# A change to a kernel

A Trainium2 kernel in raw Bass. Each change is traced through the code before it is run; then its result is given, and at the end why.

## The inputs

From the reference program:

~~~python
D_MODEL = 1024
BATCH = 1
SEQ = 512
DEPTH = 1
N_META = 16
BLOCK = 128
LEAD = BLOCK
FOX_HD = 64
FOX_HEADS = D_MODEL // FOX_HD
FOX_W = FOX_HEADS * FOX_HD
RET_HEADS = 4
RET_DK = D_MODEL // (2 * RET_HEADS)
RET_DV = 2 * RET_DK
RET_QK = RET_HEADS * RET_DK
RET_V = RET_HEADS * RET_DV
D_FF = ((8 * D_MODEL // 3 + 127) // 128) * 128
IN_SIZES = (FOX_W, FOX_W, FOX_W, FOX_HEADS, RET_QK, RET_QK, RET_V, RET_V, D_MODEL, D_MODEL)
N_IN = sum(IN_SIZES)
IN_SPLITS = [int(s) for s in np.cumsum(IN_SIZES)[:-1]]
EPS = 1e-6
GN_EPS = 1e-5
ROPE_BASE = 10000.0
FORGET_BIAS_INIT = 3.0
NEG = -1e30
_first_inputs = first_inputs
_narrow_inputs = first_inputs
CHUNK = 64
EPS_2 = 1e-5
N_BRANCH = 2
GMLP_BLOCK = 128
GMLP_WIDTH = 1024
GMLP_GROUPS = 8
GMLP_GDIM = GMLP_WIDTH // GMLP_GROUPS
SSM_INNER = 2 * D_MODEL
SSM_HEAD_DIM = 64
SSM_HEADS = SSM_INNER // SSM_HEAD_DIM
SSM_GROUPS = 4
SSM_HPG = SSM_HEADS // SSM_GROUPS
SSM_STATE = 128
SSM_CONV = 4
SSM_CHUNK = CHUNK
def setup_inputs(seed=0):
    out = dict(first_inputs(seed))
    for name, value in second_inputs(seed + 1).items():
        if name != "x":
            out[name + "_2"] = value
    for name, value in third_inputs(seed + 2).items():
        if name != "x":
            out[name + "_3"] = value
    return out
def setup_inputs(seed=0):
    import zlib
    import numpy as np
    out = dict(_drawn_inputs(seed))
    spreads = {}
    factors = {}
    for name, (base, spread) in spreads.items():
        noise = np.random.default_rng([zlib.crc32(name.encode()), seed]).standard_normal(out[name].shape)
        drawn = base * np.exp(spread * noise) if base else spread * noise
        out[name] = jnp.asarray(drawn.astype(out[name].dtype))
    for name, factor in factors.items():
        out[name] = (out[name] * factor).astype(out[name].dtype)
    return out
~~~

## The kernel

This version passes the check below. Parts that the changes do not touch are left out, as marked.

~~~python
from contextlib import ExitStack
import numpy as np
import concourse.bass as bass
from concourse import mybir
F32 = mybir.dt.float32
ALU = mybir.AluOpType
ACT = mybir.ActivationFunctionType
AX = mybir.AxisListType
P = 128
T = 512
META = 16
TM = T + META
HALF = TM // 2
NT = T // P
# ... lines 15 to 55 left out
    def wait(self, n=None):
        self.eng.wait_ge(*self.sem(self.n if n is None else n))
# ... lines 58 to 129 left out
        self.ident, self.ones, self.head_ones, self.causal = (self.sb(ctx, name, P) for name in ("identity", "ones", "head_ones", "causal_mask"))
# ... lines 131 to 134 left out
        self.work = self.sb(ctx, "work", WORK)
        self.x_landed = [self.sems.take(16) for _ in range(KD)]
        self.gain_landed, self.tables_landed, self.constants = self.sems.take(16), self.sems.take(16 * 4), self.sems.take(1)
    def bank(self, b, width=T, rows=P, at=0):
        return self.ps[0:rows, b * T + at:b * T + at + width]
    def wide(self, b, width, rows=P):
        return self.bank(b, rows=rows) if width == T else self.ps[0:rows, b * T:(b + 2) * T].rearrange("p (h n) -> p h n", n=T)[:, :, 0:HALF]
# ... lines 142 to 146 left out
    def __init__(self, K, X, U, gain, eps, made, width=T, bank=6):
        self.K, self.X, self.U, self.gain, self.eps, self.made, self.width, self.first_bank = K, X, U, gain, eps, made, width, bank
# ... lines 149 to 155 left out
        self.scaled = take(KD)
# ... lines 157 to 174 left out
        act.activation(self.u(c), self.x(c), ACT.Copy, scale=self.gain(c)).then_inc(self.unscaled.h, 1)
# ... lines 176 to 195 left out
        K, own = self.K, self.K.own_act.of(act)
        r = self.r() if self.width == T else split(self.r())
        act.wait_ge(*self.summed(1))
        own(act.activation(r, K.wide(self.first_bank, self.width), ACT.Ln, scale=1.0 / D, bias=K.eps[self.eps][:, :]))
        own.wait()
        act.activation(r, r, ACT.Exp, scale=-0.5).then_inc(self.rooted.h, 1)
# ... lines 202 to 206 left out
        self.squared, self.added, self.summed, self.rooted, self.scaled = take(KD), take(KD - 3), take(1), take(1), take(KD)
# ... lines 208 to 214 left out
        act.activation(self.u(c), self.x(c), ACT.Copy, scale=self.gain(c)).then_inc(self.unscaled.h, 1)
# ... lines 216 to 244 left out
        self.squared, self.added, self.summed, self.rooted, self.scaled = take(KD), take(KD - 3), take(2), take(3), take(KD)
# ... lines 246 to 251 left out
        K = self.K
# ... lines 253 to 259 left out
        act.activation(self.second_square(c), self.x(c), ACT.Square, scale=self.gain(c)).then_inc(self.squared.h, 1)
        if c == 0:
            act.wait_ge(*self.gained(1))
        act.activation(self.u(c), self.x(c), ACT.Copy, scale=self.K.gains[:, c:c + 1]).then_inc(self.unscaled.h, 1)
# ... lines 264 to 283 left out
        K, own, r, second = self.K, self.K.own_act.of(act), self.first_r, self.second_r
        act.wait_ge(*self.summed(1))
        own(act.activation(r, K.bank(6), ACT.Ln, scale=1.0 / D, bias=K.eps[self.eps][:, :]))
        own.wait()
        act.activation(second, r, ACT.Exp, scale=-1.0).then_inc(self.rooted.h, 1)
        act.wait_ge(*self.rooted(1))
        act.activation(r, r, ACT.Exp, scale=-0.5).then_inc(self.rooted.h, 1)
        act.wait_ge(*self.weighed(1))
        own(act.activation(second, second, ACT.Ln, scale=1.0 / D, bias=K.eps[self.second_eps][:, :]))
        own.wait()
        act.activation(second, second, ACT.Exp, scale=-0.5).then_inc(self.rooted.h, 1)
    def scale_dve(self, dve, done):
        K, own, first, second = self.K, self.K.own_dve.of(dve), self.first_r, self.second_r
# ... lines 297 to 309 left out
    def __init__(self, K, X, U, up, down, norm, width=T, conv=None, out=None):
        self.K, self.X, self.U, self.up, self.down, self.norm, self.width, self.conv, self.out = K, X, U, up, down, norm, width, conv, out
# ... lines 312 to 316 left out
        self.one, self.three, self.five, self.copied = (take(self.jobs) for _ in range(4))
# ... lines 318 to 324 left out
    def work(self, at, width=None):
# ... lines 326 to 348 left out
        K = self.K
# ... lines 350 to 366 left out
        K, own = self.K, self.K.own_pool.of(pool)
# ... lines 368 to 382 left out
        own = self.K.own_pool.of(pool)
# ... lines 384 to 406 left out
        K, norm, up = self.K, self.norm, self.up
# ... lines 408 to 425 left out
        K, up = self.K, plan is self.up
# ... lines 427 to 546 left out
        K, norm = self.K, self.norm
# ... lines 548 to 575 left out
        own = self.K.own_dve.of(dve)
# ... lines 577 to 591 left out
        K, own = self.K, self.K.own_dve.of(dve)
# ... lines 593 to 600 left out
        before = [own(dve.tensor_scalar(acc[ct], raw[ct], weight[ct][0], vector(K, name_b)(channel[ct]), ALU.mult, ALU.add))
                  for ct in range(2)]
# ... lines 603 to 617 left out
        own, at, up = self.K.own_dve.of(dve), 2 * c * TM, self.up.groups
# ... lines 619 to 633 left out
class Arena:
# ... lines 635 to 643 left out
    def blocks(self, at, count, stride, width, rows=slice(0, P)):
        flat = self.buf[rows, at - at % stride:at - at % stride + count * stride]
        return flat.rearrange("p (x n) -> p x n", n=stride)[:, :, at % stride:at % stride + width]
    def strided(self, at, *dims, rows=slice(0, P)):
        return bass.AP(self.buf, rows.start * self.width + at, [[self.width, rows.stop - rows.start]] + [list(n) for n in dims])
# ... lines 649 to 652 left out
def same(ap, count):
    return ap.unsqueeze(1).to_broadcast([ap.shape[0], count, ap.shape[1]])
# ... lines 655 to 661 left out
        self.buf, self.pitch, self.start, self.stride, self.work, self.sums = buf, pitch, start, stride, work, sums
# ... lines 663 to 696 left out
    def __init__(self, K, plans, banks, sums_at, parts_at, made=None, after=None, by_token=()):
        self.K, self.banks, self.sums_at, self.parts_at, self.made = K, banks, sums_at, parts_at, made
        self.after, self.by_token = after, by_token
# ... lines 700 to 703 left out
        self.one, self.copied, self.three, self.read_three, self.five, self.read_five = (take(n) for _ in range(6))
# ... lines 705 to 717 left out
    def bank(self, x):
        return by(self.K.bank(self.banks[x]), self.H)
# ... lines 720 to 728 left out
        K, own = self.K, self.K.own_pool.of(pool)
# ... lines 730 to 747 left out
        K, own = self.K, self.K.own_pool.of(pool)
# ... lines 749 to 795 left out
        K = self.K
# ... lines 797 to 847 left out
        own = self.K.own_dve.of(dve)
# ... lines 849 to 864 left out
        own, p = self.K.own_dve.of(dve), self.parts_at
# ... lines 866 to 881 left out
        own, first, H = self.K.own_dve.of(dve), tile * TM, self.H
# ... lines 883 to 896 left out
RET_HEADS = 4
RET_DK = 128
RET_DV = 256
PAIR_UNITS = 2 * NT
# ... lines 901 to 905 left out
JOB = 28
RET_SIDE = len(LATE) * JOB // (4 * RET_HEADS)
class FirstMixer:
    def __init__(self, K, d, tables, X, U, plans, scratch, norm):
        self.K, self.d, self.tables, self.X, self.U, self.plans, self.scratch, self.norm = K, d, tables, X, U, plans, scratch, norm
# ... lines 911 to 917 left out
        work, at = K.work, lambda start: lambda i, p: start + i * 2 * T + p * HALF_BANK
# ... lines 919 to 926 left out
        A = self.A = Arena(self.K.work, WORK)
# ... lines 928 to 938 left out
        self.meta_min, self.total = A.put(2 * PAIR_UNITS), A.put(2 * PAIR_UNITS)
# ... lines 940 to 946 left out
        self.kz, self.qx, self.st = self.L, self.L + T, self.L + 2 * T
# ... lines 948 to 957 left out
        K = self.K
# ... lines 959 to 970 left out
        A, S, tb = self.A, self.s, self.tables
# ... lines 972 to 978 left out
        A, S, tb = self.A, self.s, self.tables
# ... lines 980 to 1018 left out
        A, S, U = self.A, self.s, self.U
# ... lines 1020 to 1040 left out
        own, side, outs = self.K.own_pool.of(pool), self.side, self.outs
# ... lines 1042 to 1074 left out
        A, S = self.A, self.s
# ... lines 1076 to 1082 left out
        S = self.s
# ... lines 1084 to 1094 left out
        for _ in side:
# ... lines 1096 to 1099 left out
        K, plan = self.K, self.plans["fox_f"]
# ... lines 1101 to 1111 left out
        K, A, S = self.K, self.A, self.s
# ... lines 1113 to 1115 left out
        pe.matmul(K.bank(2, rows=NSA_HEADS), A(self.bucket, NSA_HEADS, rows), A(self.hot + part * T, T, rows), start=True, stop=True)\
          .then_inc(S["line_made"].h, 1)
    def bias_line_dve(self, dve, part):
        K, A, S = self.K, self.A, self.s
# ... lines 1120 to 1122 left out
        K, A, S = self.K, self.A, self.s
# ... lines 1124 to 1137 left out
        K, S, U, plan = self.K, self.s, self.U, self.plans["fox_k"]
# ... lines 1139 to 1160 left out
        K, S = self.K, self.s
# ... lines 1162 to 1168 left out
        K, A, S = self.K, self.A, self.s
# ... lines 1170 to 1175 left out
        S = self.s
# ... lines 1177 to 1212 left out
    def units(self):
        return [(p, h, i) for p in range(FOX_PAIRS) for i in reversed(range(NT)) for h in range(2)]
# ... lines 1215 to 1219 left out
    def attention_pe(self, pe, side):
        K, A, S = self.K, self.A, self.s
        units = self.units()
# ... lines 1223 to 1266 left out
    def scores_pe(self, pe, s):
        K, A, S = self.K, self.A, self.s
        p, _, i = self.units()[s]
# ... lines 1270 to 1300 left out
    def turn_y_pe(self, pe, p):
        K, A, S = self.K, self.A, self.s
        pe.wait_ge(*S["tails"](p + 1))
        pe.wait_ge(*S["meta_copied"](p + 1))
        for t in range(NT):
            last = pe.transpose(K.bank(5, P, P, t * P), A(self.q + p * T + t * P, P), K.ident[:, :])
        last.then_inc(S["y_turned"].h, 1)
# ... lines 1308 to 1535 left out
    def attention_act(self, act):
        K, A, S = self.K, self.A, self.s
        units = self.units()
# ... lines 1539 to 1715 left out
    def attention_dve(self, dve, own):
        K, A, S = self.K, self.A, self.s
        units = self.units()
# ... lines 1719 to 1726 left out
        for s in range(n + 8):
            p, rel = s // PAIR_UNITS, s % PAIR_UNITS
            if s < n:
                _, h, i = units[s]
# ... lines 1731 to 1776 left out
    def total_dve(self, dve, own, p):
        A, S = self.A, self.s
        total = A(self.total + (p % 2) * PAIR_UNITS, PAIR_UNITS)
# ... lines 1780 to 1787 left out
    def tail_dve(self, dve, p):
        A, S = self.A, self.s
        dve.wait_ge(*S["weighed_all"](p + 1))
        dve.tensor_tensor(by(A(self.q + p * T, T), 64), by(self.pair_bank(p), 64),
                          spread(A(self.total + (p % 2) * PAIR_UNITS, PAIR_UNITS), 64), ALU.mult).then_inc(S["tails"].h, 1)
# ... lines 1793 to 1807 left out
    def retention_dve(self, dve, own):
# ... lines 1809 to 1812 left out
        R = [A(self.R + c * RET_DV, RET_DV) for c in range(NT)]
        for h in range(RET_HEADS):
# ... lines 1815 to 1817 left out
            dve.tensor_tensor(by(A(self.st, T), P), by(K.bank(1), P), same(A(self.decay + h * P, P), NT), ALU.mult).then_inc(S["decayed"].h, 1)
# ... lines 1819 to 1821 left out
            for c in range(1, NT):
                own.wait()
                step = dve.scalar_tensor_tensor(out=R[c], in0=R[c - 1], scalar=A(self.zeta + RET_HEADS + h, 1),
# ... lines 1825 to 1827 left out
                else:
                    step.then_inc(S["stated"].h, 1)
# ... lines 1830 to 1910 left out
TILE = 16
class SecondMixer:
# ... lines 1913 to 2007 left out
    def spread_line(self, sp, j):
# ... lines 2009 to 2012 left out
        sp.dma_start(self.A(self.ab + (j % 2) * 2 * T, 2 * T), rows).then_inc(S["ab1" if j % 2 else "ab0"].h, 16)
# ... lines 2014 to 2028 left out
    def tile_pe(self, pe, place):
# ... lines 2030 to 2037 left out
        for kt in range(KD):
            if place == 0:
                pe.wait_ge(*self.norm.scaled(kt + 1))
# ... lines 2041 to 2063 left out
    def gmlp_first_pe(self, pe, m, p):
        if m in (1, 2, 5) and p == 0:
            pe.wait_ge(*self.was_read(len(self.tiles) - 3 + (1, 2, 5).index(m)))
# ... lines 2067 to 2074 left out
    def share(self, slot):
        total = (len(self.tiles) - self.first["xs"] - 2) * TILE + (len(self.gmlp.jobs) + 1) * JOB
# ... lines 2077 to 2137 left out
    def side_ready_pe(self, pe, name, m, p):
# ... lines 2139 to 2144 left out
        elif name == "w_proj_b":
            if m == 1:
                pe.wait_ge(*S["scaled"](2 * p + 2))
# ... lines 2148 to 2166 left out
    def group_pe(self, pe, g):
# ... lines 2168 to 2174 left out
        else:
            pe.wait_ge(*S["copied"](g - 1))
# ... lines 2177 to 2182 left out
    def turn_pe(self, pe, j):
# ... lines 2184 to 2187 left out
        else:
            pe.wait_ge(*S["copied"](SSM_GROUPS))
# ... lines 2190 to 2240 left out
    def gpsimd(self, pool):
# ... lines 2242 to 2245 left out
        pool.wait_ge(*self.norm.scaled(KD))
# ... lines 2247 to 2270 left out
        for n in range(2, len(D.slots)):
# ... lines 2272 to 2280 left out
            if 0 <= g < SSM_GROUPS:
                pool.wait_ge(*self.plans["w_proj_a"].done(3))
                pool.wait_ge(*S["scaled"](16))
# ... lines 2284 to 2304 left out
    def weight_pool(self, pool, j):
# ... lines 2306 to 2310 left out
        pool.tensor_tensor(seg, seg, same(A(self.cbm + (j // 4) * T, T), 2), ALU.mult).then_inc(S["weighted"].h, 1)
    def scalar(self, act):
# ... lines 2313 to 2327 left out
        for g in range(SSM_GROUPS):
# ... lines 2329 to 2331 left out
            act.activation(A(self.bt + g * T, T), K.bank(self.group_banks(g)[0]), ACT.Copy).then_inc(S["copied"].h, 1)
# ... lines 2333 to 2411 left out
    def decays_act(self, act, j):
# ... lines 2413 to 2416 left out
        act.activation(A(self.ab + at, 2 * T), A(self.ab + at, 2 * T), ACT.Exp).then_inc(S["aged_raw"].h, 1)
# ... lines 2418 to 2456 left out
    def group_root_act(self, act, own, g):
# ... lines 2458 to 2460 left out
        if g > 1:
            act.wait_ge(*S["scaled"](4 * (g - 1)))
# ... lines 2463 to 2612 left out
    def convolve_dve(self, dve, own, place):
# ... lines 2614 to 2619 left out
        for n in range(1, 4):
            own.wait()
            step = dve.scalar_tensor_tensor(out=acc[:, n:T], in0=bank[:, 0:T - n], scalar=tap[n], in1=acc[:, n:T], op0=ALU.mult, op1=ALU.add)
            if n < 3:
                own(step)
            else:
                step.then_inc(*self.read(place))
# ... lines 2627 to 2652 left out
    def aged_dve(self, dve, j):
# ... lines 2654 to 2656 left out
        dve.tensor_tensor(ce, ce, same(A(self.ct + (j // 4) * T, T), 2), ALU.mult).then_inc(S["aged"].h, 1)
# ... lines 2658 to 2681 left out
    def normalize_dve(self, dve, own, g):
        A, S = self.A, self.s
        vn = by(A(self.vn + (g % 2) * T, T), P)
# ... lines 2685 to 2690 left out
        dve.tensor_tensor(vn, vn, self.every_block(self.bias, g), ALU.add).then_inc(S["normed"].h, 1)
# ... lines 2692 to 2701 left out
    def scale_dve(self, dve, j):
# ... lines 2703 to 2705 left out
        for t in range(2 * j - 12, 2 * j - 10):
# ... lines 2707 to 2709 left out
            dve.scalar_tensor_tensor(out=y, in0=y, scalar=self.V("ssm_norm_w_2")(t), in1=A(self.r[g % 2], T), op0=ALU.mult, op1=ALU.mult)\
               .then_inc(S["scaled"].h, 1)
NSA_HEADS = 8
# ... lines 2713 to 2716 left out
CW = 32
# ... lines 2718 to 2723 left out
GATE_W = 3 * NSA_HEADS
RWKV_IN = 14
RWKV_TILES = 4
CHUNK = 64
CHUNKS = T // CHUNK
BLOCKS = 2 * NT
# ... lines 2730 to 2732 left out
class ThirdMixer:
# ... lines 2734 to 2780 left out
    def take_signals(self):
        K = self.K
        self.s = {name: K.sems.take(n) for name, n in dict(
            const_a=16 * 4, const_b=16 * 6, bias_landed=16 * P // LINES, lora_landed=16 * 2, scan_landed=16,
# ... lines 2785 to 2791 left out
            scored=64, scaled=64, probs=64, turned=64, copied=64, weighed=64, tails=8, y_turned=4, y_copied=4,
            c_scored=4, c_biased=4, c_probs=4, c_turned=4, c_copied=4, c_weighed=4, c_tail=4).items()}
# ... lines 2794 to 2800 stand in the diff
            mean=4, squared=4, var=4, inverse=4, lifted=4, logged=2, gate=4, gate_copied=4,
            scaled=4, shifted=4, out=4, out_even=4).items()}
        self.made = K.sems.take(KD)
    def early_sync(self, sp):
        A, S, d, tb = self.A, self.s, self.d, self.tables
        sp.wait_ge(*self.norm.made(KD))
        sp.dma_start(by(A(self.gw, KD * GATE_W), GATE_W),
                       d["w_in_3"][0].rearrange("(k p) n -> p k n", p=P)[:, :, 1280:1280 + GATE_W]).then_inc(S["const_a"].h, 16)
# ... lines 2809 to 2820 left out
    def sync(self, sp):
# ... lines 2822 to 2828 left out
        sp.wait_ge(*S["tails"](8))
        sp.dma_start(A(self.masks, 8 * HEAD), tb["chunk_masks"]).then_inc(S["scan_landed"].h, 16)
        sp.wait_ge(*Z["qt_ready"](4))
        sp.wait_ge(*Z["mt_copied"](4))
        sp.dma_start(A(self.g2, T), d["g2_3"][0]).then_inc(Z["g2_landed"].h, 16)
# ... lines 2834 to 2836 left out
    def gpsimd(self, pool):
# ... lines 2838 to 2856 left out
        for t in range(RWKV_TILES):
            bonus = A(self.bonus + t * T, T)
            pool.wait_ge(*S["bonus_copied"](t + 1))
            pool.wait_ge(*S["rw_ready"](RWKV_ORDER.index(8 + t) + 1))
# ... lines 2861 to 2913 left out
    def nsa_in_pe(self, pe):
# ... lines 2915 to 2926 left out
        for k in range(1, 3):
            plan.wait_full(pe, k)
            for t in range(NT):
                for kt in range(KD):
                    if k == 1 and t == 0:
                        pe.wait_ge(*self.norm.scaled(kt + 1))
# ... lines 2933 to 3032 left out
    def units(self):
        return [(i, jj, j, g, br) for i in range(NT) for jj in range(2) for j in (2 * jj, 2 * jj + 1)
                for g in range(NSA_GROUPS) for br in range(2)]
    def attention_pe(self, pe):
        K, A, S = self.K, self.A, self.s
        units = self.units()
# ... lines 3039 to 3043 left out
        for s in range(n + 3):
            if s < n:
                i, _, j, g, br = units[s]
                pe.wait_ge(*(S["scaled"](s - 1) if s > 1 else S["lora_read"](4)))
                pe.matmul(K.bank(s % 2, (i + 1) * P), A(self.q + j * T + i * P, P), A(self.ks + (2 * g + br) * T, (i + 1) * P),
                          start=True, stop=True).then_inc(S["scored"].h, 1)
            if 2 <= s < n + 2:
# ... lines 3051 to 3053 left out
                if u > 1:
                    pe.wait_ge(*S["copied"](u - 1))
                for t in range(i + 1):
                    last = pe.transpose(K.bank(2 + u % 2, P, P, t * P), A(self.L + (u % 3) * T + t * P, P), K.ident[:, :])
                last.then_inc(S["turned"].h, 1)
            if s >= 3:
                u = s - 3
                i, _, j, g, br = units[u]
                group = u // 8
                pe.wait_ge(*S["copied"](u + 1))
                if u % 8 == 0:
                    pe.wait_ge(*(S["tails"](group - 1) if group > 1 else S["rw_ready"](14)))
                wide = HEAD if u % 8 == 7 else P
                for t in range(i + 1):
                    last = pe.matmul(K.bank(4 + group % 2, wide, P, (u % 8) * HEAD), A(self.pt + (u % 2) * T + t * P, P),
# ... lines 3069 to 3079 stand in the diff
        if part == 0:
            pe.wait_ge(*(S["c_tail"](x) if x else S["rw_ready"](14)))
            for j in range(4):
                last = pe.matmul(K.bank(6, 2 * CW, P, j * 2 * CW), A(self.q + j * T + i * P, P), A(self.kc, 2 * CW), start=True, stop=True)
            last.then_inc(S["c_scored"].h, 1)
        elif part == 1:
            pe.wait_ge(*S["c_probs"](x + 1))
            for g in range(NSA_GROUPS):
                last = pe.transpose(K.bank(6, P, P, (2 + g) * P), A(self.lc + g * P, P), K.ident[:, :])
            last.then_inc(S["c_turned"].h, 1)
        else:
            pe.wait_ge(*S["c_copied"](x + 1))
            for g in range(NSA_GROUPS):
                last = pe.matmul(K.bank(6, 256, P, g * 256), A(self.ptc + g * P, P), A(self.vbd + g * 256, 256), start=True, stop=True)
            last.then_inc(S["c_weighed"].h, 1)
    def turn_y_pe(self, pe, x):
        K, A, S = self.K, self.A, self.s
        pe.wait_ge(*S["tails"](2 * x + 2))
        pe.wait_ge(*(S["y_copied"](x) if x else S["kk_rooted"](4)))
        for f in range(NT):
            last = pe.transpose(K.bank(7, P, P, f * P), A(self.yacc + x * T + f * P, P), K.ident[:, :])
        last.then_inc(S["y_turned"].h, 1)
    def scalar(self, act):
# ... lines 3103 to 3116 left out
        for br in range(2):
            for b in range(2):
# ... lines 3119 to 3123 left out
                act.activation(A.blocks(self.vv + at, 2, 2 * P, P), bank[:, :, P:2 * P], ACT.Copy).then_inc(S["kv_copied"].h, 1)
# ... lines 3125 to 3129 left out
        act.activation(A(self.gates, NT * GATE_W), K.bank(2, NT * GATE_W), ACT.Sigmoid).then_inc(S["gates_read"].h, 1)
# ... lines 3131 to 3204 left out
    def square_kk_act(self, act, t):
        S, f = self.s, self.feature_buffers(t)
        act.wait_ge(*S["rw_ready"](RWKV_ORDER.index(4 + t) + 1))
# ... lines 3208 to 3228 left out
    def attention_act(self, act):
        K, A, S = self.K, self.A, self.s
        units = self.units()
        n = len(units)
        for s in range(n + 2):
            if s >= 2:
# ... lines 3235 to 3239 left out
                act.activation(A(self.pt + (u % 2) * T, (i + 1) * P), K.bank(2 + u % 2, (i + 1) * P), ACT.Copy).then_inc(S["copied"].h, 1)
            if s < n:
                i = units[s][0]
                Ls = A(self.L + (s % 3) * T, (i + 1) * P)
                act.wait_ge(*S["scaled"](s + 1))
                act.activation(Ls, Ls, ACT.Exp, scale=-1.0, bias=A(self.stat_min + s, 1), accum_out=A(self.stat_sum + s, 1))\
                    .then_inc(S["probs"].h, 1)
            step, x = s % 16, s // 16
            if s < n and step == 5:
                act.wait_ge(*S["c_biased"](x + 1))
                seen = by(A(self.lc, 8 * CW), CW)[:, :, 0:8 * x + 7]
                act.activation(seen, seen, ACT.Exp, scale=-SCALE).then_inc(S["c_probs"].h, 1)
            if s < n and step == 8:
                act.wait_ge(*S["c_turned"](x + 1))
# ... lines 3254 to 3260 stand in the diff
        act.activation(A.blocks(self.mixed + x * P, NT, T, P), by(K.bank(7), P), ACT.Copy).then_inc(S["y_copied"].h, 1)
    def vector(self, dve):
# ... lines 3263 to 3346 left out
    def scale_compressed_dve(self, dve, own):
# ... lines 3348 to 3353 left out
        dve.tensor_scalar(by(twice, HEAD), same(x, 2), ms, None, ALU.mult).then_inc(S["kc_scaled"].h, 1)
# ... lines 3355 to 3388 left out
    def attention_dve(self, dve, own):
        K, A, S = self.K, self.A, self.s
        units = self.units()
        n = len(units)
        dve.wait_ge(*S["bias_landed"](16 * P // LINES))
        dve.wait_ge(*S["features"](4))
        for s in range(n + 3):
            if s < n:
                i, _, j, g, br = units[s]
# ... lines 3398 to 3401 left out
                dve.tensor_tensor_reduce(out=A(self.L + (s % 3) * T, w), in0=K.bank(s % 2, w),
                                         in1=A(self.bias + (g * 4 + j) * BIAS_W + (3 - i) * P, w), scale=SCALE, scalar=BIG,
                                         op0=ALU.add, op1=ALU.min, accum_out=A(self.stat_min + s, 1)).then_inc(S["scaled"].h, 1)
# ... lines 3405 to 3414 stand in the diff
        lc = by(A(self.lc, 8 * CW), CW)[:, :, 0:seen]
        low = A(self.cmp_stat, 8)
# ... lines 3417 to 3422 left out
        own(dve.tensor_tensor(lc.rearrange("p (g j) n -> p g j n", g=NSA_GROUPS), scores,
                              bias.rearrange("p (g j) n -> p g j n", g=NSA_GROUPS), ALU.add))
        own.wait()
# ... lines 3426 to 3432 stand in the diff
        dve.wait_ge(*S["c_probs"](x + 1))
        own(dve.tensor_reduce(total, by(A(self.lc, 8 * CW), CW)[:, :, 0:8 * x + 7], AX.X, ALU.add))
        own.wait()
# ... lines 3436 to 3443 stand in the diff
        K, A, S = self.K, self.A, self.s
        i, jj, _, _, _ = self.units()[group * 8]
        scale = A(self.tail, 8)
        dve.wait_ge(*S["weighed"](group * 8 + 8))
        own(dve.reciprocal(scale, A(self.stat_sum + group * 8, 8)))
        own.wait()
        gate = A(self.gates + i * GATE_W, GATE_W).rearrange("p (g j b) -> p j g b", g=NSA_GROUPS, b=3)[:, 2 * jj:2 * jj + 2, :, 1:3]
        scale4 = scale.rearrange("p (j g b) -> p j g b", g=NSA_GROUPS, b=2)
        own(dve.tensor_tensor(scale4, scale4, gate, ALU.mult))
# ... lines 3453 to 3460 stand in the diff
        dve.wait_ge(*S["c_tail"](i + 1))
        y = A(self.yacc + i * T, T).rearrange("p (g j n) -> p j g n", g=NSA_GROUPS, n=HEAD)[:, 2 * jj:2 * jj + 2]
        last = dve.tensor_tensor(y, y, out.rearrange("p (j g b n) -> p j g b n", j=2, g=2, b=2)[:, :, :, 0, :], ALU.add)
        last.then_inc(S["tails"].h, 1)
    def blk(self, at, t, x, stride, rows, width=CHUNK):
        return self.A(at + t * BLOCKS * stride + x * stride, width, rows)
    def pairs(self):
        return [(h, c, e) for c in range(NT) for h, e in ((0, 0), (1, 1), (0, 1), (1, 0))]
    def scan_pool(self, pool):
# ... lines 3470 to 3473 left out
        for t in range(RWKV_TILES):
            ends = spread(A(self.ends + t * CHUNKS, CHUNKS), CHUNK)
            if t > 1:
# ... lines 3477 to 3487 stand in the diff
        return bass.AP(self.K.ps, first * T + at, [[8 * T, P], [(second - first) * T, 2], [CHUNK, NT], [1, CHUNK]])
    def heads(self, at, t):
        return self.A.strided(at + t * T, (NT * CHUNK, 2), (CHUNK, NT), (1, CHUNK))
    def masks_of(self, i):
        return self.A(self.masks + i * HEAD, HEAD).unsqueeze(1).unsqueeze(1).to_broadcast([P, 2, NT, HEAD])
# ... lines 3493 to 3499 left out
    def scan_pe(self, pe):
        K, A, S, Z = self.K, self.A, self.s, self.z
        N = range(RWKV_TILES)
        first = [3 * (t % 2) for t in N]
        S_, INV, ST = self.si, self.si + CHUNK, self.st
# ... lines 3505 to 3509 left out
            return lambda x, e: self.blk(ST, t, x, CHUNK, half(e))
        def at_both(t):
# ... lines 3512 to 3533 stand in the diff
                    last = pe.transpose(K.bank(b + 2, P, P, c * P),
                                        A(self.ar + t * T + c * P, P), K.ident[:, :])
                last.then_inc(Z["bca_turned"].h, 1)
# ... lines 3537 to 3542 stand in the diff
                                     A(self.r + t * T + n * CHUNK, CHUNK, half(h)), self.both_of(t, n, h),
                                     start=True, stop=True, skip_group_check=True)
# ... lines 3545 to 3548 left out
                last.then_inc(Z["scb"].h, 1)
            for t in both:
                b = 4 * (t % 2)
                pe.wait_ge(*Z["scb_masked"](t + 1))
# ... lines 3553 to 3556 left out
                                     start=True, stop=True, skip_group_check=True)
                last.then_inc(Z["scc"].h, 1)
# ... lines 3559 to 3565 stand in the diff
            self.product_pe(pe, t, b, at_st(t), at_s(t))
            self.product_pe(pe, t, b + 1, at_s(t), at_st(t)).then_inc(Z["l1"].h, 1)
            pe.wait_ge(*Z["v_copied"](4))
            self.product_pe(pe, t, b + 2, lambda x, e: self.blk(self.ar, t, x, CHUNK, half(e)),
                            lambda x, e: A(self.vn + t * T + (x % NT) * P + (x // NT) * CHUNK, CHUNK, half(e))).then_inc(Z["w0"].h, 1)
        for t in N:
            b = first[t]
            pe.wait_ge(*Z["l1_copied"](t + 1))
            pe.wait_ge(*Z["inv1"](t + 1))
# ... lines 3575 to 3601 left out
        for t in N:
            b = first[t]
            pe.wait_ge(*Z["l4_grown"](t + 1))
            if t < 2:
# ... lines 3606 to 3611 stand in the diff
            pe.wait_ge(*Z["m1_copied"](t + 1))
            pe.wait_ge(*Z["x16"](t + 1))
# ... lines 3614 to 3650 left out
        pe.wait_ge(*S["y_copied"](4))
# ... lines 3652 to 3662 left out
        for t in N:
            if t > 1:
                pe.wait_ge(*Z["y_copied"](t - 1))
# ... lines 3666 to 3690 left out
        for _ in rest:
# ... lines 3692 to 3699 left out
        for k in range(2, plan.slots):
            plan.wait_full(pe, k)
            for ct in range(2 * k, 2 * k + 2):
# ... lines 3703 to 3708 stand in the diff
        return self.K.bank(4 + 2 * (t % 2) + e)
    def transition_pe(self, pe, t):
# ... lines 3711 to 3752 left out
    def early_products_pe(self, pe):
# ... lines 3754 to 3759 left out
        pe.wait_ge(*Z["g2_landed"](16))
# ... lines 3761 to 3771 left out
    def centre_pe(self, pe, t):
        Z = self.z
        pe.wait_ge(*Z["y_copied"](t + 1))
        pe.wait_ge(*(Z["lifted"](t - 1) if t > 1 else Z["y_copied"](3)))
        pe.matmul(self.K.bank(4 + t % 2), self.A(self.centre, P), self.A(self.st + t * T, T), start=True, stop=True).then_inc(Z["mean"].h, 1)
    def variance_pe(self, pe, t):
        Z = self.z
        pe.wait_ge(*Z["squared"](t + 1))
        pe.wait_ge(*(Z["logged"](1) if t > 1 else Z["y_copied"](4)))
# ... lines 3781 to 3783 left out
    def scale(self, t):
        return self.A(self.si + t * T, T)
    def scan_act(self, act):
        K, A, S, Z = self.K, self.A, self.s, self.z
        N = range(RWKV_TILES)
        first = [3 * (t % 2) for t in N]
        def copy(dst, src, name):
            act.activation(dst, src, ACT.Copy).then_inc(Z[name].h, 1)
        def s_of(t):
# ... lines 3793 to 3799 stand in the diff
            act.activation(self.U[:, self.bn + t * T:self.bn + (t + 1) * T], K.bank(b), ACT.Copy)
# ... lines 3801 to 3806 stand in the diff
            act.wait_ge(*Z["inv1"](t + 1))
            act.activation(s_of(t), by(K.bank(b), CHUNK), ACT.Copy)
            copy(A(self.st + t * T, T), K.bank(b + 1), "l1_copied")
            act.wait_ge(*Z["w0"](t + 1))
            copy(A(self.v + t * T, T), K.bank(b + 2), "w0_copied")
        for t in N:
# ... lines 3813 to 3815 left out
            copy(A(self.st + t * T, T), K.bank(b + 2), "l2_copied")
        for t in N:
            act.wait_ge(*Z["l3"](t + 1))
            copy(A(self.st + t * T, T), K.bank(first[t] + 1), "l3_copied")
# ... lines 3820 to 3841 left out
        for t in N:
            act.wait_ge(*Z["lifted"](t + 1))
            act.activation(self.square(t), A(self.st + t * T, T), ACT.Square).then_inc(Z["squared"].h, 1)
# ... lines 3845 to 3852 left out
    def scan_dve(self, dve):
# ... lines 3854 to 3858 left out
        def inv_of(t):
            return A.blocks(self.si + t * 2 * T + CHUNK, BLOCKS, 2 * CHUNK, CHUNK)
        def s_of(t):
            return A.blocks(self.si + t * 2 * T, BLOCKS, 2 * CHUNK, CHUNK)
        def grow(t, bank, name):
            dve.tensor_tensor(inv_of(t), inv_of(t), bank, ALU.add).then_inc(Z[name].h, 1)
        dve.wait_ge(*S["scan_landed"](16))
        for both in (N[0:2], N[2:4]):
            for t in both:
                b = 4 * (t % 2)
                dve.wait_ge(*Z["scb"](t + 1))
                dve.tensor_tensor(A.two(self.si + t * 2 * T, self.rr + t * 2 * T, BLOCKS, 2 * CHUNK, CHUNK),
                                  K.ps[:, b * T:(b + 2) * T].rearrange("p (x b n) -> p x b n", b=2, n=CHUNK),
# ... lines 3872 to 3883 stand in the diff
                   .then_inc(Z["scc_masked"].h, 1)
        for t in N:
# ... lines 3886 to 3905 left out
        for t in N:
# ... lines 3907 to 3910 left out
            dve.tensor_tensor(r, r, self.bank_pair(b, b + 1, NT * CHUNK), ALU.add).then_inc(Z["qt_ready"].h, 1)
# ... lines 3912 to 3924 left out
        for t in N:
            dve.wait_ge(*Z["mean"](t + 1))
            dve.tensor_copy(A(self.st + t * T, T), K.bank(4 + t % 2)).then_inc(Z["lifted"].h, 1)
        for t in N:
# ... lines 3929 to 3931 left out
            dve.scalar_tensor_tensor(out=y, in0=y, scalar=V("ln_x_w_3")(t), in1=self.scale(t), op0=ALU.mult, op1=ALU.mult)\
               .then_inc(Z["scaled"].h, 1)
            dve.wait_ge(*S["bonus_ready"](t + 1))
            dve.wait_ge(*Z["scaled"](t + 1))
# ... lines 3936 to 4019 left out
def three_blocks_kernel(nc, d, tables, columns, scratch, sums, out):
    with ExitStack() as ctx:
# ... lines 4022 to 4050 left out
        def _(sp):
# ... lines 4052 to 4060 left out
        def _(pool):
# ... lines 4062 to 4073 left out
        def _(pe):
# ... lines 4075 to 4083 left out
        def _(act):
# ... lines 4085 to 4098 left out
        def _(dve):
# ... lines 4100 to 4108 left out
def shape_tables():
# ... lines 4110 to 4126 left out
    masks = [near[0] & (fr < to), fr <= to, fr < to, fr <= to, near[0] & (fr > to), near[1] & ~near[0] & (fr > to),
# ... lines 4128 to 4173 left out
~~~

## The check

Each version is built for the chip and then run in the instruction-level simulator with its race detector on. The run must end, and the outputs must be finite and agree with the reference within bounds. A version can fail by a data race, a semaphore race, a deadlock, NaN or inf, wrong values, a read of memory that it has not written, or a refusal by the build. The simulator fills memory that was never written with NaN and refuses most reads of bytes that still belong to an earlier tile.

## Change 1, to the kernel above

~~~diff
--- before.py
+++ after.py
@@ -2794,7 +2794,7 @@
     def take_scan_signals(self):
         K = self.K
         self.z = {name: K.sems.take(n) for name, n in dict(
-            g2_landed=16, be_ready=4, v_turned=4, v_copied=4, bca_turned=4, bca_copied=4, scb=4, scb_masked=4, ab_masked=4, scc=4, scc_masked=4,
+            g2_landed=16, be_ready=4, v_turned=4, v_copied=4, bca_turned=4, bca_copied=4, scb=4, scb_masked=4, st_masked=4, ab_copied=4, rk_masked=4, scc=4, scc_masked=4,
             inv1=4, w0=4, w0_copied=4, l1=4, l1_copied=4, l2=4, l2_copied=4, l2_grown=4, l3=4, l3_copied=4, l3_grown=4, l4=4, l4_grown=4,
             m1=4, m1_copied=4, x16=4, m2=4, m2_grown=4, m3=4, m3_copied=4, x32=4, m4=4, m4_grown=4, gu=4, gu_copied=4,
             mt_copied=4, qt=4, qt_ready=4, fed=4, chained=24, state=28, y_started=4, y_done=4, y_copied=4,
@@ -3069,11 +3069,10 @@
                                      A(self.vv + t * 2 * P + br * P + g * HEAD, wide), start=t == 0, stop=t == i)
                 last.then_inc(S["weighed"].h, 1)
             step = s % 16
-            if s < n and step in (3, 6, 9):
-                self.compressed_pe(pe, s // 16, (3, 6, 9).index(step))
+            if s < n and step in (3, 7, 10):
+                self.compressed_pe(pe, s // 16, (3, 7, 10).index(step))
             if s >= 16 and step == 13:
                 self.turn_y_pe(pe, s // 16 - 1)
-        self.turn_y_pe(pe, NT - 1)
     def compressed_pe(self, pe, x, part):
         K, A, S = self.K, self.A, self.s
         i = x
@@ -3254,7 +3253,6 @@
                 act.activation(A(self.ptc, 2 * P), K.bank(6, 2 * P, P, 2 * P), ACT.Copy).then_inc(S["c_copied"].h, 1)
             if s >= 16 and step == 15:
                 self.copy_y_act(act, x - 1)
-        self.copy_y_act(act, NT - 1)
     def copy_y_act(self, act, x):
         K, A, S = self.K, self.A, self.s
         act.wait_ge(*S["y_turned"](x + 1))
@@ -3405,10 +3403,16 @@
             step, x = s % 16, s // 16
             if s < n and step == 4:
                 self.compressed_scores_dve(dve, own, x)
-            if s < n and step == 10:
+            if s < n and step == 9:
+                self.compressed_scale_dve(dve, own, x)
+            if s < n and step == 11:
                 self.compressed_tail_dve(dve, own, x)
-            if s >= 10 and (s - 10) % 8 == 0:
-                self.tail_dve(dve, own, (s - 10) // 8)
+            if s >= 12 and s % 8 == 4:
+                self.tail_dve(dve, own, (s - 12) // 8)
+            if s >= 12 and s % 8 == 5:
+                self.add_tail_dve(dve, own, (s - 13) // 8)
+        self.tail_dve(dve, own, n // 8 - 1)
+        self.add_tail_dve(dve, own, n // 8 - 1)
     def compressed_scores_dve(self, dve, own, x):
         K, A, S = self.K, self.A, self.s
         i, seen = x, 8 * x + 7
@@ -3426,7 +3430,7 @@
         own(dve.tensor_reduce(low, lc, AX.X, ALU.min))
         own.wait()
         dve.tensor_tensor(lc, lc, spread(low, seen), ALU.subtract).then_inc(S["c_biased"].h, 1)
-    def compressed_tail_dve(self, dve, own, x):
+    def compressed_scale_dve(self, dve, own, x):
         K, A, S = self.K, self.A, self.s
         i = x
         total, scale = A(self.cmp_stat + 8, 8), A(self.cmp_stat + 16, 8)
@@ -3436,8 +3440,11 @@
         own(dve.reciprocal(total, total))
         own.wait()
         dve.wait_ge(*S["gates_read"](2))
-        own(dve.tensor_tensor(scale, total, A(self.gates + i * GATE_W, GATE_W)[:, 0:GATE_W:3], ALU.mult))
-        own.wait()
+        self.compressed_scaled = own(dve.tensor_tensor(scale, total, A(self.gates + i * GATE_W, GATE_W)[:, 0:GATE_W:3], ALU.mult))
+    def compressed_tail_dve(self, dve, own, x):
+        K, A, S = self.K, self.A, self.s
+        i, scale = x, A(self.cmp_stat + 16, 8)
+        own.wait(self.compressed_scaled)
         dve.wait_ge(*S["c_weighed"](x + 1))
         dve.tensor_tensor(by(A(self.yacc + i * T, T), HEAD), by(K.bank(6), HEAD), spread(scale, HEAD), ALU.mult).then_inc(S["c_tail"].h, 1)
     def tail_dve(self, dve, own, group):
@@ -3453,8 +3460,12 @@
         own.wait()
         out = A(self.tmp, T)
         own(dve.tensor_tensor(by(out, HEAD), by(K.bank(4 + group % 2), HEAD), spread(scale, HEAD), ALU.mult))
-        at_tail = own.n
-        own.wait()
+        self.tail_scaled = own.n
+    def add_tail_dve(self, dve, own, group):
+        A, S = self.A, self.s
+        i, jj, _, _, _ = self.units()[group * 8]
+        out = A(self.tmp, T)
+        own.wait(self.tail_scaled)
         parts = out.rearrange("p (x b n) -> p x b n", b=2, n=HEAD)
         own(dve.tensor_tensor(parts[:, :, 0, :], parts[:, :, 0, :], parts[:, :, 1, :], ALU.add))
         own.wait()
@@ -3477,11 +3488,21 @@
                 pool.wait_ge(*Z["bca_turned"](t - 1))
             pool.tensor_tensor(by(A(self.be[t % 2], T), CHUNK), by(A(self.r + t * T, T), CHUNK), ends, ALU.mult)
             pool.tensor_tensor(by(A(self.ce[t % 2], T), CHUNK), by(A(self.k + t * T, T), CHUNK), ends, ALU.mult).then_inc(Z["be_ready"].h, 1)
-        for t in range(RWKV_TILES):
-            p = A.blocks(self.si + t * 2 * T, BLOCKS, 2 * CHUNK, CHUNK)
-            pool.wait_ge(*Z["scb_masked"](t + 1))
-            pool.tensor_tensor(A.blocks(self.si + t * 2 * T + CHUNK, BLOCKS, 2 * CHUNK, CHUNK), p, same(A(self.masks + 7 * HEAD, HEAD), BLOCKS),
-                               ALU.add).then_inc(Z["inv1"].h, 1)
+        for both in ((0, 1), (2, 3)):
+            for t in both:
+                pool.wait_ge(*Z["ab_copied"](t + 1))
+                pool.tensor_tensor(self.heads(self.st, t), self.ab(t), self.masks_of(4), ALU.mult).then_inc(Z["st_masked"].h, 1)
+            for t in both:
+                p = A.blocks(self.si + t * 2 * T, BLOCKS, 2 * CHUNK, CHUNK)
+                pool.wait_ge(*Z["scb_masked"](t + 1))
+                pool.tensor_tensor(A.blocks(self.si + t * 2 * T + CHUNK, BLOCKS, 2 * CHUNK, CHUNK), p, same(A(self.masks + 7 * HEAD, HEAD), BLOCKS),
+                                   ALU.add).then_inc(Z["inv1"].h, 1)
+            for t in both:
+                pool.wait_ge(*Z["scc"](t + 1))
+                pool.tensor_tensor(self.heads(self.r, t), self.ab(t), self.masks_of(5), ALU.mult)
+                pool.tensor_tensor(self.heads(self.k, t), self.ab(t), self.masks_of(6), ALU.mult).then_inc(Z["rk_masked"].h, 1)
+    def ab(self, t):
+        return self.A.strided(self.lc if t % 2 else self.vn + 4 * T, (NT * CHUNK, 2), (CHUNK, NT), (1, CHUNK))
     def both_of(self, t, n, h):
         return self.A.strided(self.ar + t * T + n * CHUNK, (4 * T, 2), (1, CHUNK), rows=half(h))
     def bank_pair(self, first, second, at=0):
@@ -3512,22 +3533,22 @@
             return lambda x, e: self.blk(S_, t, x, 2 * CHUNK, half(e), 2 * CHUNK)
         pe.wait_ge(*S["rw_ready"](14))
         for t in N:
-            pe.wait_ge(*(S["c_tail"](4), S["y_copied"](4), Z["v_copied"](1), Z["v_copied"](2))[t])
+            pe.wait_ge(*(S["c_tail"](4), S["scaled"](64), S["scaled"](64), S["copied"](64))[t])
             for c in range(NT):
-                last = pe.transpose(K.bank(6 + t % 2, P, P, c * P), A(self.v + t * T + c * P, P), K.ident[:, :])
+                last = pe.transpose(K.bank(self.v_bank(t), P, P, c * P), A(self.v + t * T + c * P, P), K.ident[:, :])
             last.then_inc(Z["v_turned"].h, 1)
-        pe.wait_ge(*S["copied"](64))
-        pe.wait_ge(*S["tails"](8))
         for first_of_pair in (0, 2):
             both = (first_of_pair, first_of_pair + 1)
             for t in both:
                 b = 4 * (t % 2)
                 pe.wait_ge(*Z["be_ready"](t + 1))
+                if t == 0:
+                    pe.wait_ge(*Z["v_copied"](4))
                 if t == 1:
-                    pe.wait_ge(*Z["v_copied"](4))
+                    self.turn_y_pe(pe, NT - 1)
                 if t > 1:
                     pe.wait_ge(*Z["scc_masked"](t - 1))
-                    pe.wait_ge(*Z["ab_masked"](t - 1))
+                    pe.wait_ge(*Z["ab_copied"](t - 1))
                 for c in range(NT):
                     pe.transpose(K.bank(b, P, P, c * P), A(self.be[t % 2] + c * P, P), K.ident[:, :])
                     pe.transpose(K.bank(b + 1, P, P, c * P), A(self.ce[t % 2] + c * P, P), K.ident[:, :])
@@ -3537,6 +3558,8 @@
             for t in both:
                 b = 4 * (t % 2)
                 pe.wait_ge(*Z["bca_copied"](t + 1))
+                if t == 1:
+                    pe.wait_ge(*S["y_copied"](4))
                 for h, c, e in self.pairs():
                     n = 2 * c + e
                     last = pe.matmul(K.ps[half(e), (b + h) * T + c * P:(b + h) * T + (c + 1) * P],
@@ -3559,7 +3582,8 @@
         for t in N:
             b = first[t]
             pe.wait_ge(*Z["scc_masked"](min(t + 3, 4)))
-            pe.wait_ge(*Z["ab_masked"](min(t + 3, 4)))
+            pe.wait_ge(*Z["ab_copied"](min(t + 3, 4)))
+            pe.wait_ge(*Z["st_masked"](t + 1))
             if t > 1:
                 pe.wait_ge(*Z["l1_copied"](t - 1))
                 pe.wait_ge(*Z["w0_copied"](t - 1))
@@ -3606,6 +3630,7 @@
                 pe.wait_ge(*Z["l3_grown"](t + 3))
             else:
                 pe.wait_ge(*Z["m1_copied"](t - 1))
+            pe.wait_ge(*Z["rk_masked"](t + 1))
             self.product_pe(pe, t, b, lambda x, e: self.blk(self.r, t, x, CHUNK, half(e)), at_inv(t)).then_inc(Z["m1"].h, 1)
         for t in N:
             b = first[t]
@@ -3703,6 +3728,8 @@
                 for kt in range(KD):
                     last = self.out_product_pe(pe, ct, kt)
                 last.then_inc(*((K.stream.used, 1) if ct % 2 else (Z["out_even"].h, 1)))
+    def v_bank(self, t):
+        return (6, 0, 1, 2)[t]
     def chain_bank(self, t):
         return self.K.bank((6, 7, 4, 5)[t])
     def y_bank(self, t, e):
@@ -3793,7 +3820,7 @@
             return A.blocks(self.si + t * 2 * T, BLOCKS, 2 * CHUNK, CHUNK)
         for t in N:
             act.wait_ge(*Z["v_turned"](t + 1))
-            copy(A(self.vn + t * T, T), K.bank(6 + t % 2), "v_copied")
+            copy(A(self.vn + t * T, T), K.bank(self.v_bank(t)), "v_copied")
         for t in N:
             b = 4 * (t % 2)
             act.wait_ge(*Z["bca_turned"](t + 1))
@@ -3801,6 +3828,14 @@
             act.activation(self.U[:, self.cn + t * T:self.cn + (t + 1) * T], K.bank(b + 1), ACT.Copy)
             copy(A(self.an + t * T, T).rearrange("p (h c n) -> p c h n", h=2, n=CHUNK),
                  K.bank(b + 2).rearrange("p (c h n) -> p c h n", h=2, n=CHUNK), "bca_copied")
+            if t == 0:
+                self.copy_y_act(act, NT - 1)
+            if t % 2:
+                for x in (t - 1, t):
+                    act.wait_ge(*Z["scb"](x + 1))
+                    if x > 1:
+                        act.wait_ge(*Z["rk_masked"](x - 1))
+                    copy(self.ab(x), self.bank_pair(4 * (x % 2) + 2, 4 * (x % 2) + 3), "ab_copied")
         for t in N:
             b = first[t]
             act.wait_ge(*Z["l1"](t + 1))
@@ -3872,12 +3907,7 @@
                                   mask(0, 2).rearrange("p x (b n) -> p x b n", n=CHUNK), ALU.mult).then_inc(Z["scb_masked"].h, 1)
             for t in both:
                 b = 4 * (t % 2)
-                ab = self.bank_pair(b + 2, b + 3)
-                dve.tensor_tensor(self.heads(self.st, t), ab, self.masks_of(4), ALU.mult)
                 dve.wait_ge(*Z["scc"](t + 1))
-                dve.wait_ge(*Z["be_ready"](t + 1))
-                dve.tensor_tensor(self.heads(self.r, t), ab, self.masks_of(5), ALU.mult)
-                dve.tensor_tensor(self.heads(self.k, t), ab, self.masks_of(6), ALU.mult).then_inc(Z["ab_masked"].h, 1)
                 products = K.ps[:, b * T:(b + 2) * T].rearrange("p (x b n) -> p b x n", b=2, n=CHUNK)
                 dve.tensor_tensor(by(A(self.ar + t * T, T), CHUNK), products[:, 0], mask(2), ALU.mult)
                 dve.tensor_tensor(A.blocks(self.rr + t * 2 * T + CHUNK, BLOCKS, 2 * CHUNK, CHUNK), products[:, 1], mask(3), ALU.mult)\
~~~

### Trace

1. The diff, in order.
 - Signals: `ab_masked` goes; `st_masked`, `ab_copied` and `rk_masked` (4 each) come in.
 - PE attention: compressed parts at steps 3, 7, 10; the last `turn_y_pe` (bank 7) leaves the loop's end.
 - ACT attention: the last `copy_y_act` leaves the loop's end.
 - DVE attention: compressed scale at step 9, compressed tail at step 11, `tail_dve` at s%8==4, `add_tail_dve` at s%8==5, group 7 after the loop; `cmp_stat`, `tmp` and `yacc` are touched.
 - Pool scan: three masking products per t, reading `self.ab(t)` and `self.masks`, writing `st`, `r`, `k`.
 - PE scan: v transposes in banks 6, 0, 1, 2; waits replaced; last y turn before t=1.
 - ACT scan: `v_bank`, last y copy after t=0, copies of banks b+2 and b+3 into `ab`.
 - DVE scan: three mask products and the `be_ready` wait removed.

2. Tail counts. With n=64 the DVE loop runs s=0..66. `tail_dve` runs at 12, 20, ..., 60, groups 0..6. `add_tail_dve` runs at 13, ..., 61, also groups 0..6. The trailing pair does group 7, so `tails` reaches 8. Weighed(8) is made at PE s=10, before DVE s=12. PE group 2 starts at s=19 and waits `tails`(1), made at DVE s=13. Group 7 starts at s=59 and waits `tails`(6), made at s=53. No cycle.

3. Is `tmp` overwritten between the split halves? Between s=12 and s=13 the DVE runs only the score reduction into `L`. At step 4 the compressed scores precede `tail_dve`. `own.wait(self.tail_scaled)` covers the read after write. The removed local `at_tail` has no other use in the function, whose lines are all printed.

4. Compressed chain for x=0. PE s=3 scores, DVE s=4 biases, ACT s=5 exponentiates, PE s=7 turns, ACT s=8 copies, PE s=10 weighs, DVE s=9 scales and s=11 applies. For x=1, PE s=19 waits `c_tail`(1) from DVE s=11. The last is `c_tail`(4) at s=59. `own.wait(self.compressed_scaled)` takes the return of `own(...)`; its body is left out, though the existing list `before = [own(...)...]` also keeps such returns. `add_tail_dve` at s=13 waits `c_tail`(1), and `c_tail` was issued at s=11.

5. v transposes. t=0 uses bank 6 after `c_tail`(4), its last attention reader. t=1 uses bank 0 after `scaled`(64), whose last reader was s=62. t=2 uses bank 1, last read by s=63. t=3 uses bank 2 after `copied`(64), covering u=62. ACT copies each from the same `v_bank(t)`. The first bca turn takes banks 0, 1, 2 after `v_copied`(4), which also puts it behind `copied`(64) on ACT. The removed `tails`(8) guard matters for banks 4 and 5; those are first written at t=1, after `turn_y_pe(3)` waits `tails`(8). The bank 7 y data is protected from scb of t=1 by `y_copied`(4). These PSUM handoffs are ordered.
 The `vn` writes now precede the last y turn, and the `an` write of t=0 is not ordered behind it; their placement is left out.

6. Can the scan deadlock? ACT t=0 copies bca, then waits `y_turned`(4). PE, before the t=1 bca transposes, waits `tails`(8) and `y_copied`(3), neither of which depends on that ACT wait. ACT t=1 waits `bca_turned`(2), then scb(1) and scb(2). PE supplies them after `bca_copied`(1), (2) and `y_copied`(4). PE t=2 waits `scc_masked`(1) and `ab_copied`(1). ACT x=2 waits `rk_masked`(1), which Pool gives after scc(1). For the last trip, x=3 waits `rk_masked`(2), similarly from the first Pool pair. No circle appears.

7. `ab` lifetime. ab(0) and ab(2) share `vn + 4*T`; ab(1) and ab(3) share `lc`. Each is 2*4*64=512 columns. ACT's waits on `rk_masked`(1) and (2) protect reuse. The `lc` view seen elsewhere is 256 columns; what follows it, and what stands after `vn`, is left out. Pool operands are all SBUF, as the Trainium skill's PSUM page requires of GpSimd. PSUM banks b+2 and b+3 are read by ACT while PE and DVE work in b and b+1.

8. Consumers. PE l1 waits `st_masked(t + 1)`; m1 waits `rk_masked(t + 1)`. Pool writes `r` and `k` after scc(t+1), so PE's scb reads of `r` are done. Pool's own earlier be/ce reads of `r` and `k` are covered by its wait for scc(t+1), which PE raises after waiting for `be_ready`(t+1); the removed DVE `be_ready` wait is no longer needed for them. Any use of `k` between l1 and m1 would be in left-out lines.

9. Who writes `self.masks` before Pool's first product? SP does: `sp.wait_ge(*S["tails"](8))`, then `sp.dma_start(A(self.masks, 8 * HEAD), tb["chunk_masks"]).then_inc(S["scan_landed"].h, 16)`. The visible wait on the landing is DVE's `dve.wait_ge(*S["scan_landed"](16))`. Before the change Pool read mask 7 only after `scb_masked`(t+1), a DVE increment behind that wait, so it was covered. Now Pool's first mask read is `self.masks_of(4)` after `ab_copied`(1).

10. Does `ab_copied`(1) imply the landing? It follows ACT's scb(1) wait. scb(1) follows PE's `bca_copied`(1), `be_ready`, `v_copied`(4) and `turn_y_pe(3)` with `tails`(8). `tails`(8) only permits SP to issue the DMA. No scb matmul waits for `scb_masked` at that point. The Trainium skill's DMA page says only the full completion count of 16 means that the data landed. Hence the printed chain leaves the DMA write of `masks` and Pool's read of masks 4 unordered. The inv1 product that does wait `scb_masked`(1) comes later on Pool. A wait among the four left-out lines at the head of `scan_pool` could cover it, but none is printed.

11. Weighing. Bank reuse, counts and deadlock checks come out ordered. The earliest printed fault is Pool's mask 4 read beside the `chunk_masks` DMA, missing an edge on every schedule unless a hidden Pool wait supplies it. The race detector would be expected to report that pair before stale values could matter at an output. Hidden placements of `vn` and `ab` are a smaller uncertainty of the same kind. The forecast is a data race, held moderately because of the unseen head of `scan_pool`.

Verdict before the run: it fails with a data race (chance of passing: 40 in 100).

### Result

The version failed with a data race.

~~~text
RaceCondition: Single-core race (core 0)
READ(work) without proper synchronization with prior op WRITE(work) that updates stage_signal_138 to 24, but this READ only waited on stage_signal_138 >= 8. The prior op is SDMA packets on HWDGE queue of SP (qSPDynamicHW) engines 0,1,2,3,4,5,6,7,8,9,10,11,12,13,14,15 (#358 on engine 0).
Prior Instruction I-651 :  SP DMACopy wait:S[stage_signal_50]>=25 out=[dt.float32@work_set+32627:[[35200, 128], [1, 512]]] in=[dt.float32@table_chunk_masks_set:[[512, 128], [1, 512]]] queue=qSPDynamicHW mode=Copy oob_is_err=True cce_op=AluOpType.bypass single_packet=False ant_dge_precooked=True  update:S[stage_signal_138]+=16
Current Instruction I-2778 :  PL TensorTensor wait:S[stage_signal_69]>=73 out=[dt.float32@work_set+2048:[[35200, 128], [1, 512]]] in=[dt.float32@work_set+29696:[[35200, 128], [1, 512]], dt.float32@work_set+32883:[[35200, 128], [0, 2], [0, 4], [1, 64]]] op=AluOpType.mult  update:S[stage_signal_68]++1
~~~

## Trying a fix

Steps 9 and 10 found it. `stage_signal_138` is `scan_landed`: the DMA raises it to 24, Pool knows only 8. The read at 32883 is `masks` at 32627 plus 4*64, after `ab_copied`(1). Pool needs its own wait for 16, once, before all three masked products.

~~~diff
--- before.py
+++ after.py
@@ -3489,4 +3489,5 @@
             pool.tensor_tensor(by(A(self.be[t % 2], T), CHUNK), by(A(self.r + t * T, T), CHUNK), ends, ALU.mult)
             pool.tensor_tensor(by(A(self.ce[t % 2], T), CHUNK), by(A(self.k + t * T, T), CHUNK), ends, ALU.mult).then_inc(Z["be_ready"].h, 1)
+        pool.wait_ge(*self.s["scan_landed"](16))
         for both in ((0, 1), (2, 3)):
             for t in both:
~~~

The wait counts the full 16 of the `chunk_masks` DMA, so every later Pool read of masks 4 to 7 follows the landing. That DMA needs `tails`(8), which waits for nothing Pool does after this point, so no circle should form. Counts and memory totals stay unchanged. The remaining risk is a hidden overlap of `vn`, `an` or the `ab` areas with buffers still live in attention, whose placements are left out. Chance of passing: 77 in 100.

The patched version passed the check.

The run confirms that the wait cures the race and that no second fault stands behind it in the check; the patched version was not run on a chip. It adds one needed edge and keeps every moved product on Pool. "Pool needs its own wait for 16" is too strong: a wait on `scb_masked`(1) before the first product would order it too, but would hold that product behind a DVE product it does not read.

## Why change 1 failed

The deciding rule is on the Trainium skill's DMA page: only the full count means that all the data landed. Before the change DVE made the mask 4, 5 and 6 products behind `dve.wait_ge(*S["scan_landed"](16))`, and Pool's mask 7 read stood behind `scb_masked`, which DVE raises after that wait. A chip could multiply by stale words; whether the DMA usually lands in time was not run.

The trace in hindsight. The forecast was right, for the right cause. Steps 9 and 10 decided it, and both hold. Steps 9 to 11 left open whether the unprinted head of `scan_pool` held the missing wait; the message settles that it did not. The patched version, which adds only one Pool wait, settles for the check the doubts of steps 5, 7 and 11 about where `vn`, `an` and `ab` lie, step 8's about uses of `k` in left-out lines, and step 4's about what `own(...)` returns.

To carry over. When a product moves from one engine to another, list every operand's writer, constant tables loaded by DMA included, and check that the new engine's first read is ordered after each writer has completed. For a DMA the full landing count shows that, waited for directly or through a chain that passes a wait on it.
